# A change to a kernel

A Trainium2 kernel in raw Bass. Each change is traced through the code before it is run; then its result is given, and at the end why.

## The inputs

From the reference program:

~~~python
D_MODEL = 1024
BATCH = 1
SEQ = 1024
DEPTH = 1
HEAD_DIM = 64
N_DIFF_HEADS = 4
DIFF_V_DIM = 2 * HEAD_DIM
N_SB_HEADS = 8
DIFF_QK_WIDTH = N_DIFF_HEADS * 2 * HEAD_DIM
DIFF_V_WIDTH = N_DIFF_HEADS * DIFF_V_DIM
SB_WIDTH = N_SB_HEADS * HEAD_DIM
MIX_WIDTH = DIFF_V_WIDTH + SB_WIDTH
QKV_WIDTH = 2 * DIFF_QK_WIDTH + DIFF_V_WIDTH + 3 * SB_WIDTH
QKV_SPLITS = (DIFF_QK_WIDTH, 2 * DIFF_QK_WIDTH, 2 * DIFF_QK_WIDTH + DIFF_V_WIDTH,
              2 * DIFF_QK_WIDTH + DIFF_V_WIDTH + SB_WIDTH,
              2 * DIFF_QK_WIDTH + DIFF_V_WIDTH + 2 * SB_WIDTH)
D_FF = 2816
CONV_WIDTH = 3
N_BUCKETS = 32
MAX_DISTANCE = 128
Q_BLOCK = 128
RMS_EPS = 1e-6
N_Q_HEADS = 8
N_KV_HEADS = 2
WINDOW = 128
ATTN_BLOCK = WINDOW
ROPE_THETA = 10000.0
MLSTM_HEADS = 4
MLSTM_HEAD_DIM = 128
MLSTM_CHUNK = 64
CONV_WIDTH_2 = 4
D_FF_2 = -(-8 * D_MODEL // (3 * 256)) * 256
NORM_EPS = 1e-6
ATTN_Q_WIDTH = N_Q_HEADS * HEAD_DIM
ATTN_KV_WIDTH = N_KV_HEADS * HEAD_DIM
def setup_inputs(seed=0):
    out = dict(first_inputs(seed))
    for name, value in second_inputs(seed + 1).items():
        if name != "x":
            out[name + "_2"] = value
    return out
def setup_inputs(seed=0):
    import zlib
    import numpy as np
    out = dict(_drawn_inputs(seed))
    spreads = {}
    factors = {'lambda_q1': 3.807,
     'lambda_k1': 2.765,
     'lambda_q2': 36.486,
     'conv_b': 6.666,
     'b_ada_2': 2.702,
     'g_pre_mix_2': 3.89,
     'g_post_mix_2': 4.034,
     'conv_b_2': 64.0,
     'attn_sinks_2': 60.403,
     'mlstm_norm_w_2': 5.517,
     'g_pre_ffn_2': 3.221,
     'g_post_ffn_2': 4.134}
    for name, (base, spread) in spreads.items():
        noise = np.random.default_rng([zlib.crc32(name.encode()), seed]).standard_normal(out[name].shape)
        drawn = base * np.exp(spread * noise) if base else spread * noise
        out[name] = __import__('jax').numpy.asarray(drawn.astype(out[name].dtype))
    for name, factor in factors.items():
        out[name] = (out[name] * factor).astype(out[name].dtype)
    return out
~~~

## The kernel

This version passes the check below. Parts that the changes do not touch are left out, as marked.

~~~python
import math
from contextlib import ExitStack
from collections import namedtuple
import numpy as np
import concourse.bass as bass
from concourse import mybir
F32 = mybir.dt.float32
F32R = mybir.dt.float32r
I32 = mybir.dt.int32
ALU = mybir.AluOpType
ACT = mybir.ActivationFunctionType
AX = mybir.AxisListType.X
P = 128
S = 1024
D = 1024
HALF = 512
KT = D // P
NB = S // P
DFF = 2816
NJ = DFF // P
# ... lines 21 to 31 left out
NL, ND = NJ - 2, NJ - 3
N_QKV, N_WO, N_FFN, N_PROJ, N_GATE, N_EARLY, N_BR, N_OUT = 24, 15, 3 * NJ + 11, 23, 16, 8, 8, 16
C_QKV = 0
C_WO = C_QKV + N_QKV
C_FFN1 = C_WO + N_WO
# ... lines 37 to 41 left out
C_OUT = C_BR + N_BR
C_FFN2 = C_OUT + N_OUT
N_CHUNKS = C_FFN2 + N_FFN
RAW = 2
SL = 3
# ... lines 47 to 85 left out
def build(nc, A):
    ctx = ExitStack()
    with ctx:
        at = [-(-nc.sbuf_base // 32) * 32]
        def place(name, shape, dt=F32, offset=None):
            if offset is None:
                offset = at[0]
                at[0] += -(-4 * int(np.prod(shape[1:])) // 32) * 32
            return nc.alloc_sbuf_tensor_at(name, shape, dt, offset=offset, align_bytes=32)
        raw = place("raw", [P, RAW, 1024])
        wh = place("wh", [P, SL, 1024], F32R)
        wl = place("wl", [P, SL, 1024], F32R)
        HH_AT = at[0]
        hh = place("hh", [P, KT, S], F32R)
        hl = place("hl", [P, KT, S], F32R)
        hhf = place("hhf", [P, KT, S], F32, HH_AT)
        hlf = place("hlf", [P, KT, S], F32, HH_AT + 4 * KT * S)
        hh_read = hh[:].bitcast(F32)
        ARENA = 26 * S + 64
        ARENA_AT = at[0]
        arena = place("arena", [P, ARENA])
        ah = place("ah", [P, KT, S], F32R, ARENA_AT)
# ... lines 108 to 114 stand in the diff
        modc = place("modc", [P, 48])
        foldc = place("foldc", [P, 32])
        small = place("small", [P, P])
        dsm = place("dsm", [P, 64])
        ps = ctx.enter_context(nc.psum_tensor("ps", [P, 8 * HALF], F32))
        def T(n, k=1):
            return arena[:, n * S:(n + k) * S]
# ... lines 122 to 127 left out
        def bank(b, n=1):
            return ps[:, b * HALF:(b + n) * HALF]
# ... lines 130 to 145 left out
        gate0 gate1 b_sg b_a b_m b_s b_hi b_lo x2_in out_d
        """.split()
        Z = namedtuple("Semaphores", names)(*[ctx.enter_context(nc.semaphore(n)) for n in names])
        e_dram = nc.dram_tensor("e_scratch", (HD_DIFF, P, ONEHOT_W), F32, kind="Internal").ap()
# ... lines 150 to 155 stand in the diff
        strips = lambda t: [t[:, i * HALF:(i + 1) * HALF] for i in range(t.shape[1] // HALF)]
        NRM1 = NormBuffers(sq=strips(T(16, 2)) + strips(T(21, 2)), rstd=[bank(6), bank(7)], tmp=[[bank(4), bank(5)], strips(T(19, 2))], total=strips(T(23)))
        flat = lambda t: t.rearrange("p f t -> p (f t)")
        SPLIT_H = ([hh[:, f] for f in range(KT)], [hl[:, f] for f in range(KT)])
        SPLIT_A = ([ah[:, f] for f in range(KT)], [al[:, f] for f in range(KT)])
        JOBS, SB_JOBS = 8, 4
        Q_T, K_T = [T(0), T(2)], [T(1), T(3)]
        HV = [T(4 + r).rearrange("p (b n) -> p b n", b=NB) for r in range(2)]
        HVT = T(6)
        O1 = [T(7 + i) for i in range(JOBS)]
        S_U = [T(15), T(16), T(11)]
        S_B = [[T(17), T(18)], [T(19), T(20)]]
        S_AT = [[T(21), T(22)], [T(23), T(24)]]
# ... lines 169 to 222 left out
        def last_turn(s):
            side, lo, hi = turned(s)[-1]
# ... lines 225 to 244 left out
        GATED = [(gated[:, b, 0], gated[:, b, 1]) for b in range(2)]
        CG, CV = [T(20), T(21)], [T(22), T(23)]
# ... lines 247 to 272 left out
        def unit(group, u):
# ... lines 274 to 278 left out
        def unit_chunk(group, u, p):
            i, half = T_UNITS[u]
            c0 = (C_FFN1, C_FFN2)[group // 2]
            return (tail_at(c0) + 7 * half if group % 2 else c0 + 4 * half) + 2 * i + p
# ... lines 283 to 291 left out
        ML_SUBS = [(2 * h + c, h, c, k, max(0, (k - 4 * c) * P)) for h in range(HD_ML) for c in range(2)
# ... lines 293 to 338 left out
        B_G = [[arena[:, R4 + (2 * r + i) * S:R4 + (2 * r + i + 1) * S] for i in range(2)] for r in range(2)]
        B_T = [[arena[:, UNITS_AT + (2 * r + i) * S:UNITS_AT + (2 * r + i + 1) * S] for i in range(2)] for r in range(2)]
        def ffn_gate(c0, j):
            return c0 + 3 * j + 3
        def tail_at(c0):
# ... lines 344 to 349 stand in the diff
            def x_part(first, end, half, sem):
                sp.dma_start(X1.rearrange("p (f t) -> p f t", f=KT)[:, first:end, half_of(half)],
                             A.x.rearrange("f p t -> p f t")[:, first:end, half_of(half)]).then_inc(sem, 16)
            x_part(0, 4, 0, Z.x_in0)
            x_part(4, KT, 0, Z.x_in1)
            for c in range(RAW):
                sp.dma_start(raw[:, c], A.w[c]).then_inc((Z.raw0, Z.raw1)[c], 16)
            x_part(0, KT, 1, Z.x_in2)
            def load(c, s, n):
                sp.wait_ge(Z.split_done, n)
                sp.dma_start(raw[:, s], A.w[bass.ds(c, 1)].rearrange("a p n -> p (a n)")).then_inc(
                    (Z.raw0, Z.raw1)[s], 16)
            def weights(c):
                sp.wait_ge(Z.split_done, c - RAW + 1)
                sp.dma_start(raw[:, c % RAW], A.w[c]).then_inc((Z.raw0, Z.raw1)[c % RAW], 16)
            for c in range(RAW, 6 + RAW):
                weights(c)
            for s in range(FILL_STEPS):
                if s < 48:
                    if s == 0:
                        sp.wait_ge(Z.n_lo, 16)
                    else:
                        sp.wait_ge(Z.mod_acc, s)
                    sp.dma_start(MOD_IN, A.w_ada[s % 8, :, (s // 8) * 1024:(s // 8 + 1) * 1024]).then_inc(Z.mod_in, 16)
                for n in range(6, C_WO + SL):
# ... lines 375 to 386 stand in the diff
                pool.wait_ge((Z.raw0, Z.raw1)[r], loaded)
                pool.sem_inc(Z.pace, 1)
                pool.tensor_copy(wh[:, s], raw[:, r]).then_inc(Z.wt_hi, 1)
                pool.wait_ge(Z.wt_hi, n + 1)
                pool.tensor_tensor(wl[:, s], raw[:, r], wh[:, s].bitcast(F32), ALU.subtract).then_inc(Z.split_done, 1)
            for c in range(6):
                if c >= SL:
                    pool.wait_ge(Z.chunk_done, c - SL + 1)
                split(c % RAW, c % SL, 16 * (c // RAW + 1), c)
            def split_chunks(first, end):
                with pool.Fori(0, (end - first) // (RAW * SL)) as i:
                    for u in range(RAW * SL):
                        c = first + u
                        pool.wait_ge(Z.chunk_done, i * (RAW * SL) + (c - SL + 1))
                        split(c % RAW, c % SL, i * (16 * SL) + 16 * (c // RAW + 1), i * (RAW * SL) + c)
                for c in range(end - (end - first) % (RAW * SL), end):
                    pool.wait_ge(Z.chunk_done, c - SL + 1)
                    split(c % RAW, c % SL, 16 * (c // RAW + 1), c)
# ... lines 405 to 410 left out
            def o_split(i):
                pool.wait_ge(Z.o_norm, 2 * i + 2)
                pool.wait_ge(Z.d_w, A_N - NB - SB_N + i)
                pool.tensor_copy(hh[:, i], O1[i]).then_inc(Z.o_hi, 1)
                pool.wait_ge(Z.o_hi, i + 1)
                pool.tensor_tensor(hl[:, i], O1[i], hh_read[:, i], ALU.subtract).then_inc(Z.o_lo, 1)
            for s in range(FILL_STEPS):
# ... lines 418 to 420 left out
                for n in range(6, C_WO + SL):
                    if split_step(n) == s:
                        pool.wait_ge(Z.chunk_done, n - SL + 1)
                        split(n % RAW, n % SL, 16 * (n // RAW + 1), n)
# ... lines 425 to 431 stand in the diff
                    t = hhf[:, f, quarter(q)]
                    pool.tensor_tensor(t, Q_TMP[q][f // 2], t, ALU.add).then_inc(Z.q_px, 1)
        @block.tensor
        def _(pe):
            def product(out, slot, k, xh, xl, start, stop):
                w = slice(k * P, (k + 1) * P)
                pe.matmul(out, wh[:, slot, w], xh, start=start, stop=False)
                pe.matmul(out, wh[:, slot, w], xl, start=False, stop=False)
                return pe.matmul(out, wl[:, slot, w], xh, start=False, stop=stop)
# ... lines 441 to 491 left out
            def a_scores(s):
# ... lines 493 to 510 left out
                if i < SB_JOBS:
                    for side in range(2):
                        pe.matmul(bank(2 * side, 2)[:, w - P:w], masks[:, 0], masks[:, 1], start=False, stop=True,
                                  skip_group_check=True).then_inc(Z.z_full, 1)
            def a_turn(s, side, lo, hi):
                n = T_AT["a", s, side, lo]
                if job(s) < SB_JOBS:
                    pe.wait_ge(Z.s_a, 2 * s + side + 1)
                    src = S_B[side][s % 2]
                else:
                    pe.wait_ge(Z.d_w, s - SB_N + 1)
                    src = D_P0[s % 3]
# ... lines 523 to 567 left out
            for s in range(A_END):
# ... lines 569 to 579 left out
                for n, turn in enumerate(turning[1:]):
                    count = min(left, -(-left // (len(turning) - n)))
# ... lines 582 to 643 left out
            def last_quarters(c, gate_read, value_read):
                def down(q, f, i):
                    m = KT * q + f
                    if i == 0:
                        if m < 2:
                            pe.wait_ge(Z.t_y, 16 + T_BANK[0].index(Q_BANK[m]) + 1)
                        elif m < 4:
# ... lines 651 to 659 stand in the diff
                    last = product(bank(Q_BANK[m])[:, 0:QUARTER], (c + i) % SL, f, xh[:, quarter(q)], xl[:, quarter(q)], i == 0, i == 2)
                    if i == 2:
                        last.then_inc(Z.t_dn, 1)
                for i in range(3):
                    for f in range(4):
                        down(0, f, i)
# ... lines 666 to 677 left out
            def ffn(c0, use, x, act):
                fb = NL * use
                gate_free = (Z.g_cv, 2) if use == 0 else (Z.g_lin, 1)
                val_free = (Z.v_cv, 2) if use == 0 else (Z.f_prod, 1)
                gate_base, val_base = (0, 0) if use == 0 else (fb, fb)
                def up(j, c):
                    pe.wait_ge(Z.split_done, c + 1)
                    pe.wait_ge(gate_free[0], j * gate_free[1] + gate_base)
                    tile(slot_of[0], 0, x)
                    pe.wait_ge(Z.split_done, c + 2)
                    pe.wait_ge(val_free[0], j * val_free[1] + val_base)
                    tile(slot_of[1], 2, x)
                def down(j, b, c, slot):
                    pe.wait_ge(Z.split_done, c + 1)
                    pe.wait_ge(Z.a_lo, j + (fb + 1))
                    for o in range(16):
                        f, half = o % KT, o // KT
                        pe.wait_ge(Z.dn_free, j * 16 + (16 * ND * use + o + 1))
# ... lines 696 to 705 stand in the diff
                            pe.wait_ge(Z.n_lo, ready + k + 1)
                        last = product(bank(b), c % SL, k, x[0][k][:, half_of(half)], x[1][k][:, half_of(half)], k == 0, k == KT - 1)
# ... lines 708 to 730 left out
                pe.wait_ge(Z.split_done, c0 + 9)
                pe.wait_ge(Z.h_lo, 4 * head + 3)
                for o in range(16):
# ... lines 734 to 736 left out
                    elif o == 2:
                        gate_read(head, 2)
                    elif o == 3:
                        value_read(head, 2)
                    pe.wait_ge(Z.dn_free, 16 * ND * use + o + 1)
                    last = product(bank(4 + o % 4), (c0 + 8) % SL, f, act[0][0][:, t], act[0][1][:, t], True, True)
# ... lines 743 to 759 stand in the diff
                    for f in features:
                        if i == 0:
                            half_free(half, f)
                        last = product(bank(T_BANK[half][f]), c % SL, f, xh[:, half_of(half)], xl[:, half_of(half)], i == 0, i == 2)
# ... lines 764 to 767 left out
                def half_free(half, f):
                    b = T_BANK[half][f]
                    if half == 0 and f < 4:
                        pe.wait_ge(Z.dn_free, 16 * ND * (use + 1) + f + 1)
                    elif half == 0:
                        (gate_read, value_read)[b // 2](tail, b % 2)
                    elif f < 2:
# ... lines 775 to 777 left out
                    elif f < 4:
                        (gate_read, value_read)[f - 2](tail, 3)
                    elif f == 4:
# ... lines 781 to 789 stand in the diff
                low, high = range(4), range(4, KT)
                half_down(0, 0, range(KT))
                half_down(1, 0, low)
                half_down(2, 0, low)
# ... lines 794 to 799 stand in the diff
                gate_read(tail, 2)
                half_tile(tail, 3, 0)
# ... lines 802 to 883 left out
            def m_scores(s):
                w, h, c, k, lo = ML_SUBS[s]
# ... lines 886 to 925 left out
            def w_turn(n, g, jp):
# ... lines 927 to 934 left out
                blocks = range(4 * jp, 4 * jp + 4) if n else range(1, 8, 2)
# ... lines 936 to 970 left out
            for s in range(W_STEPS):
# ... lines 972 to 993 left out
                for i, turn in enumerate(turning[1:]):
                    count = -(-left // (len(turning) - i))
# ... lines 996 to 1021 left out
        def _(act):
# ... lines 1023 to 1092 left out
            def projected(use, y, x, split, shift, first_units):
# ... lines 1094 to 1163 left out
            def fill_out(n):
                i, kind, half = 1 + n // 6, n // 2 % 3, n % 2
                dst = (Q_T[i % 2], K_T[i % 2], HVT)[kind]
# ... lines 1167 to 1180 left out
            def turn_out(s, side, lo, hi):
                act.wait_ge(Z.t_full, T_AT["a", s, side, lo] + 1)
                dst = S_AT[side][s % 2] if job(s) < SB_JOBS else D_WT[s % 2]
# ... lines 1184 to 1189 left out
            def d_exp(s, m):
# ... lines 1191 to 1193 left out
                dst, i = D_P1[s % 2] if m else D_P0[s % 3], 2 * (s % 2) + m
# ... lines 1195 to 1277 left out
            def pace(sem, value):
                act.wait_ge(sem, value)
                act.sem_inc(Z.pace, 1)
# ... lines 1281 to 1497 left out
            def m_weights(steps):
                for s in steps:
                    w, h, c, k, lo = ML_SUBS[s]
# ... lines 1501 to 1610 left out
            def gates_load(f):
                if f >= 2:
                    act.wait_ge(Z.b_m, f - 1)
                act.dma_start(B_G[f % 2][0], sg_dram[4 + f]).then_inc((Z.gate0, Z.gate1)[f % 2], 16)
                act.dma_start(B_G[f % 2][1], sg_dram[12 + f]).then_inc((Z.gate0, Z.gate1)[f % 2], 16)
# ... lines 1616 to 1619 left out
            for f in range(KT):
                act.wait_ge((Z.gate0, Z.gate1)[f % 2], 32 * (f // 2 + 1))
                for i in range(2):
                    act.activation(B_G[f % 2][i], B_G[f % 2][i], ACT.Sigmoid).then_inc(Z.b_sg, 1)
                act.wait_ge(Z.b_s, f + 1)
                act.activation(SPLIT_A[0][f], B_T[f % 2][0], ACT.Copy).then_inc(Z.b_hi, 1)
                if f + 2 < KT:
                    gates_load(f + 2)
            act.preload_act_table_set("natural_log_exp_and_others")
# ... lines 1629 to 1656 stand in the diff
                              hhf[:, first:end, half_of(half)]).then_inc(Z.out_d, 16)
            YF2 = [hlf[:, f] for f in range(KT)]
# ... lines 1659 to 1693 left out
        def _(dve):
# ... lines 1695 to 1707 left out
                def add(f, half):
                    n, total = (KT - 1) * half + f, nrm.rstd[half]
                    dve.wait_ge(Z.n_sq, KT * half + f + 1)
                    if f > 1:
                        dve.wait_ge(Z.n_sum, n - 1)
                    dve.tensor_tensor(nrm.total[half] if f == KT - 1 else total, total, nrm.sq[f], ALU.add).then_inc(Z.n_sum, 1)
# ... lines 1714 to 1726 left out
                            add(f, 1)
            def tail_sum(use, y, half, f):
# ... lines 1729 to 1735 stand in the diff
                dve.wait_ge(Z.r_sq, KT * r + f + 1)
                if f > 1:
# ... lines 1738 to 1740 left out
            def post(use, y, x, gain, r, half, first=0, end=KT):
                t = half_of(half)
                def add(f):
                    dve.wait_ge(Z.f_y, 16 * use + KT * half + f + 1)
                    dve.tensor_tensor(x[f][:, t], post_tmp(use, f), x[f][:, t], ALU.add).then_inc(Z.f_x, 1)
# ... lines 1746 to 1748 left out
                if first == 0 and half and use < 3:
                    dve.wait_ge(Z.n_lo, 16 * (use + 1) + KT)
# ... lines 1751 to 1779 left out
            def unit_low(group, u):
                i, half, t, _, _ = unit(group, u)
                hi, lo = unit_gated(group, u)
                dve.wait_ge(Z.h_hi, 4 * group + u + 1)
                dve.tensor_tensor(lo[:, t], CV[i][:, t], hi[:, t].bitcast(F32), ALU.subtract).then_inc(Z.h_lo, 1)
            def projected(use, y, f_gain, x, n_gain, split, shift):
                r = 4 * use
                for half in range(2):
                    for f in range(1, KT):
                        running_add(r + 2 * half, half, f)
                    for f in range(KT):
                        post(use, y, x, f_gain, r + 2 * half, half, f, f + 1)
                        if f >= 2:
                            running_add(r + 2 * half + 1, half, f - 1)
                    running_add(r + 2 * half + 1, half, KT - 1)
                    norm(use + 1, x, n_gain, r + 2 * half + 1, split, shift, half)
# ... lines 1796 to 1916 left out
            def down_sums(y, j, use, c):
                dve.wait_ge(Z.dn_free, j * 16 + (16 * ND * use + 4))
                for o in range(16):
                    f, half = o % KT, o // KT
                    if o < 15:
                        dve.wait_ge(Z.dn_done, j * 15 + (15 * ND * use + o + 1))
                    else:
                        dve.wait_ge(Z.chunk_done, c + 1)
                    t = y[f][:, half * HALF:(half + 1) * HALF]
                    dve.tensor_tensor(t, bank(4 + o % 4), t, ALU.add).then_inc(Z.dn_free, 1)
# ... lines 1927 to 1935 left out
            def unit_taps(group, u, p):
# ... lines 1937 to 1939 left out
                src = bank(banks[p])
# ... lines 1941 to 2074 left out
            for n in range(N_PROJ):
# ... lines 2076 to 2109 left out
                if 14 <= n < 19:
                    i = n - 14
                    dst = T(i)
# ... lines 2113 to 2120 left out
            def m_diag(s):
                w, h, c, k, lo = ML_SUBS[s]
# ... lines 2123 to 2227 left out
            for f in range(KT):
# ... lines 2229 to 2233 left out
                dve.tensor_tensor(t, bank(4 * (f % 2), 2), B_G[f % 2][0], ALU.mult).then_inc(Z.b_a, 1)
                dve.tensor_tensor(u, bank(4 * (f % 2) + 2, 2), B_G[f % 2][1], ALU.mult).then_inc(Z.b_m, 1)
                dve.wait_ge(Z.b_a, f + 1)
                dve.wait_ge(Z.b_m, f + 1)
                dve.tensor_tensor(t, t, u, ALU.add).then_inc(Z.b_s, 1)
                dve.wait_ge(Z.b_hi, f + 1)
                dve.tensor_tensor(SPLIT_A[1][f], t, SPLIT_A[0][f].bitcast(F32), ALU.subtract).then_inc(Z.b_lo, 1)
            Y2t, X2t = [T(16 + f) for f in range(KT)], [hhf[:, f] for f in range(KT)]
            YF2 = [hlf[:, f] for f in range(KT)]
            dve.wait_ge(Z.x2_in, 16)
            projected(2, Y2t, lambda f: foldc[:, 16 + f:17 + f], X2t, lambda f: foldc[:, 24 + f:25 + f], SPLIT_A, 24)
            def ffn2_step(j, b, c, sums):
                sums()
                dve.wait_ge(Z.g_lin, j + (NL + 1))
                dve.wait_ge(Z.chunk_done, c + 2)
                dve.tensor_tensor(CV[b], bank(2, 2), CG[b], ALU.mult).then_inc(Z.f_prod, 1)
                dve.wait_ge(Z.a_hi, j + (NL + 1))
                dve.tensor_tensor(GATED[b][1], CV[b], GATED[b][0].bitcast(F32), ALU.subtract).then_inc(Z.a_lo, 1)
# ... lines 2252 to 2258 stand in the diff
                unit_low(2, u)
            product2(2, 3)
            down_first(YF2, 1, C_FFN2 + 8, 0, 4)
            unit_low(2, 3)
            dve.wait_ge(Z.h_lo, 12)
# ... lines 2264 to 2273 stand in the diff
                product2(3, u)
                unit_low(3, u)
            dve.wait_ge(Z.dn_free, 4 + 32 * ND)
            for f in range(KT):
                tail_sum(1, YF2, 0, f)
# ... lines 2279 to 2284 stand in the diff
            unit_low(3, 2)
            tail2_post(0, 6, KT)
# ... lines 2287 to 2305 left out
            def quarter_residual(q, f):
                dve.wait_ge(Z.f_y, Q_Y3 + KT * q + f + 1)
                t = X2t[f][:, quarter(q)]
# ... lines 2309 to 2311 left out
                if f >= 2:
                    quarter_add(f - 1)
# ... lines 2314 to 2319 stand in the diff
                    quarter_residual(0, f - 1)
                if f + 2 < KT:
# ... lines 2322 to 2339 left out
def kernel(**a):
# ... lines 2341 to 2345 left out
    part = lambda w, i: w[:, i * P:(i + 1) * P]
    qkv = chunks(np.concatenate([part(w, i) for three in ((sq, sk, sv), (dq, dk, dv)) for i in range(4) for w in three], axis=1), N_QKV)
    w_o = chunks(np.concatenate([a["w_o"][0][512:], a["w_o"][0][:512]], axis=0), KT)
    up = chunks(a["w_up"][0], 2 * NJ)
# ... lines 2350 to 2402 left out
~~~

## The check

Each version is built for the chip and then run in the instruction-level simulator with its race detector on. The run must end, and the outputs must be finite and agree with the reference within bounds. A version can fail by a data race, a semaphore race, a deadlock, NaN or inf, wrong values, a read of memory that it has not written, or a refusal by the build. The simulator fills memory that was never written with NaN and refuses most reads of bytes that still belong to an earlier tile.

## Change 1, to the kernel above

~~~diff
--- before.py
+++ after.py
@@ -108,7 +108,9 @@
         al = place("al", [P, KT, S], F32R, ARENA_AT + 4 * KT * S)
         gated = place("gated", [P, 2, 2, S], F32R, ARENA_AT + 4 * 16 * S)
         gated2 = place("gated2", [P, 2, S], F32R, ARENA_AT + 4 * 24 * S)
+        MASKS_AT = at[0]
         masks = place("masks", [P, 4, P], F32R)
+        weight_sum = place("weight_sum", [P, HALF], F32, MASKS_AT)
         cols = place("cols", [P, N_COLS])
         mats = place("mats", [P, N_KEPT])
         wsm = place("wsm", [P, 80])
@@ -150,6 +152,9 @@
         x2_dram = nc.dram_tensor("x2_scratch", (P, KT * S), F32, kind="Internal").ap()
         m_dram = nc.dram_tensor("m_scratch", (HD_ML, S), F32, kind="Internal").ap()
         sg_dram = nc.dram_tensor("gate_scratch", (20, P, S), F32, kind="Internal").ap()
+        Reused = namedtuple("Reused", "x_sum x_hi x_lo copied c_sum x2_out0 x2_out1 a21_out a21_in x2_in0 x2_in1")
+        R = Reused(x_sum=Z.b_a, x_hi=Z.b_hi, x_lo=Z.b_lo, copied=Z.b_sg, c_sum=Z.b_s, x2_out0=Z.x_in0, x2_out1=Z.x_in1,
+                   a21_out=Z.x_in2, a21_in=Z.mask_in, x2_in0=Z.x2_in, x2_in1=Z.tab)
         block = ctx.enter_context(nc.Block())
         X1 = T(8, 8)
         Y1 = T(0, 8)
@@ -344,6 +349,34 @@
             return c0 + 3 * NL + 3
         def half_of(half):
             return slice(half * HALF, (half + 1) * HALF)
+        ST_FIRST = 4
+        ST_N = NL - ST_FIRST
+        ST_UNITS, ST_BLOCKS = 9, 7
+        C_ST = ffn_gate(C_FFN2, ST_FIRST)
+        ST_DONE = NL + ST_FIRST
+        ST_LAST = ST_DONE + 2 * ST_N
+        def counted(c):
+            return c + (ST_UNITS - 3) * ST_N if c >= tail_at(C_FFN2) else c
+        def st_unit(n, i):
+            return n * ST_UNITS + (C_ST + i + 1)
+        def st_slot(n, i):
+            h = (2 * (C_ST % SL) + ST_UNITS * n + i) % (2 * SL)
+            return h // 2, h % 2
+        LO, HI = slice(0, HALF), slice(HALF, S)
+        S_F32 = [[hhf[:, i, LO] for i in range(4)], [hhf[:, i, HI] for i in range(4)],
+                 [hhf[:, 4 + i, LO] for i in range(4)], [hhf[:, 4 + i, HI] for i in range(4)]]
+        S_LOW = [[hh[:, i, LO] for i in range(4)], [hh[:, i, HI] for i in range(4)],
+                 [hh[:, 4 + i, LO] for i in range(4)], [hh[:, 4 + i, HI] for i in range(4)]]
+        S_HIGH = [[al[:, i, HI] for i in range(4)], [ah[:, i, HI] for i in range(4)],
+                  [gated2[:, i // 2, half_of(i % 2)] for i in range(4)], [gated[:, 0, i // 2, half_of(i % 2)] for i in range(4)]]
+        S_AT_HI = {2: 0, 1: 1, 0: 2, 3: 3}
+        A_BLOCK = {(r, q): [(ah[:, 4 * q + i, half_of(r)], al[:, 4 * q + i, half_of(r)]) for i in range(4)]
+                   for r, q in ((0, 0), (0, 1), (1, 0), (1, 1))}
+        S_BLOCK = [[(S_HIGH[m][i], S_LOW[m][i]) for i in range(4)] for m in range(4)]
+        ST_GATE, ST_SUM, ST_SUM7, ST_COPY = T(20), T(22)[:, LO], T(22)[:, HI], T(23)[:, LO]
+        A21_DRAM = [sg_dram[0:4, :, half_of(i)].rearrange("f p t -> p f t") for i in range(2)]
+        A21 = [a[:, 0:4, HI].bitcast(F32) for a in (ah, al)]
+        x2_half = lambda half: (x2_dram.rearrange("p (f t) -> p f t", f=KT)[:, :, half_of(half)], hhf[:, :, half_of(half)])
         BY_HALF = [(f, half) for half in range(2) for f in range(KT)]
         @block.sync
         def _(sp):
@@ -375,12 +408,37 @@
                     if split_step(n) == s:
                         weights(n + RAW)
             first = C_WO + SL + RAW
-            loops = (N_CHUNKS - first) // RAW
+            loops = (C_ST + 2 - first) // RAW
             with sp.Fori(0, loops) as i:
                 for s in range(RAW):
                     load(i * RAW + (first + s), (first + s) % RAW, i * RAW + (first + s - 1))
-            for c in range(first + loops * RAW, N_CHUNKS):
+            for c in range(first + loops * RAW, C_ST + 2):
                 weights(c)
+            sp.wait_ge(Z.split_done, st_unit(0, 5))
+            sp.dma_start(raw[:, C_ST % RAW], A.w[C_ST + 2]).then_inc((Z.raw0, Z.raw1)[C_ST % RAW], 16)
+            def st_load(n, u):
+                c, r = n * 3 + C_ST, (C_ST + 3 * u) % RAW
+                load(c, r, n * ST_UNITS + (st_unit(0, 6) - ST_UNITS))
+                load(c + 1, 1 - r, n * ST_UNITS + (st_unit(0, 8) - ST_UNITS))
+                load(c + 2, r, n * ST_UNITS + st_unit(0, 5))
+            with sp.Fori(0, (ST_N - 2) // 2) as i:
+                for u in range(2):
+                    st_load(i * 2 + (1 + u), 1 + u)
+            last = ST_N - 1
+            for c in range(3 * last, 3 * last + 3):
+                sp.wait_ge(Z.split_done, (st_unit(last - 1, 6), st_unit(last - 1, 8), st_unit(last, 5))[c - 3 * last])
+                sp.dma_start(raw[:, (C_ST + c) % RAW], A.w[C_ST + c]).then_inc((Z.raw0, Z.raw1)[(C_ST + c) % RAW], 16)
+            for c in range(tail_at(C_FFN2), N_CHUNKS):
+                n = c - tail_at(C_FFN2)
+                sp.wait_ge(Z.split_done, (st_unit(last, 6), st_unit(last, 8))[n] if n < RAW else counted(c) - RAW + 1)
+                sp.dma_start(raw[:, c % RAW], A.w[c]).then_inc((Z.raw0, Z.raw1)[c % RAW], 16)
+                if n == 0:
+                    sp.wait_ge(Z.chunk_done, st_unit(last, 6))
+                    for i in range(2):
+                        sp.dma_start(A21[i], A21_DRAM[i]).then_inc(R.a21_in, 16)
+                elif n in (2, 3):
+                    dram, x2 = x2_half(n - 2)
+                    sp.dma_start(x2, dram).then_inc((R.x2_in0, R.x2_in1)[n - 2], 16)
         @block.gpsimd
         def _(pool):
             def split(r, s, loaded, n):
@@ -425,7 +483,101 @@
             pool.wait_ge(Z.chunk_done, N_QKV)
             for i in range(JOBS - 1):
                 o_split(i)
-            split_chunks(C_WO + SL, N_CHUNKS)
+            def split_chunk(c):
+                pool.wait_ge(Z.chunk_done, counted(c) - SL + 1)
+                split(c % RAW, c % SL, 16 * (c // RAW + 1), c)
+            def x_sums(phase):
+                for i in range(4):
+                    n = 4 * phase + i
+                    (s1, s2, s3, s4), strip = [t[i] for t in S_F32], S_F32
+                    a = [[(t[i][0].bitcast(F32), t[i][1].bitcast(F32)) for t in (A_BLOCK[r, 0], A_BLOCK[r, 1])] for r in range(2)]
+                    dst, p, q, op = ((s1, *a[1][1], ALU.add), (s3, *a[1][0], ALU.add), (s1, s1, s3, ALU.add), (s2, *a[0][0], ALU.add),
+                                     (s3, s2, s3, ALU.subtract), (s2, s1, s2, ALU.subtract), (s4, *a[0][1], ALU.add),
+                                     (s4, s4, s2, ALU.subtract))[phase]
+                    if n == 0:
+                        pool.wait_ge(Z.n_lo, 64)
+                        pool.wait_ge(R.x2_out0, 32)
+                    if phase == 3 and i == 0:
+                        pool.wait_ge(R.x2_out1, 32)
+                    if phase in (2, 4, 5, 7):
+                        pool.wait_ge(R.x_sum, KT + n - 3)
+                    pool.tensor_tensor(dst, p, q, op).then_inc(R.x_sum, 1)
+            def x_low(m):
+                for i in range(4):
+                    n = KT + 4 * S_AT_HI[m] + i
+                    pool.wait_ge(R.x_hi, n + 1)
+                    pool.tensor_tensor(S_LOW[m][i], S_F32[m][i], S_HIGH[m][i].bitcast(F32), ALU.subtract).then_inc(R.x_lo, 1)
+            split_chunks(C_WO + SL, C_FFN2 + 10)
+            for c, phases in ((10, (0, 1, 2)), (11, (3, 4)), (12, ()), (13, (5, 6)), (14, (7,))):
+                for phase in phases:
+                    x_sums(phase)
+                split_chunk(C_FFN2 + c)
+            x_low(2)
+            def st_split(n, u, between=None):
+                g, v = (C_ST + 3 * u) % RAW, (C_ST + 3 * u + 1) % RAW
+                loads = lambda k: n * 3 + (C_ST + k)
+                raws = (Z.raw0, Z.raw1)
+                b11, b21, b12, b22 = raw[:, g, LO], raw[:, g, HI], raw[:, v, LO], raw[:, v, HI]
+                ops, units = n * 13 + C_ST, n * ST_UNITS + C_ST
+                def part(i, src, hi_count, first_use=None):
+                    slot, at_half = st_slot(u, i)
+                    w = slice(at_half * HALF, (at_half + 1) * HALF)
+                    if isinstance(n, int) and n == 0 and i < 6:
+                        pool.wait_ge(Z.chunk_done, C_ST - 2 + i // 2)
+                    else:
+                        pool.wait_ge(Z.chunk_done, units + (i - 5))
+                    pool.sem_inc(Z.pace, 1)
+                    pool.tensor_copy(wh[:, slot, w], src).then_inc(Z.wt_hi, 1)
+                    pool.wait_ge(Z.wt_hi, ops + hi_count)
+                    pool.tensor_tensor(wl[:, slot, w], src, wh[:, slot, w].bitcast(F32), ALU.subtract).then_inc(Z.split_done, 1)
+                def weight_add(dst, p, q, splits, count):
+                    pool.wait_ge(Z.split_done, units + splits)
+                    pool.wait_ge(Z.wt_hi, ops + count)
+                    pool.tensor_tensor(dst, p, q, ALU.subtract).then_inc(Z.wt_hi, 1)
+                def arrived(k):
+                    r, c = (C_ST + 3 * u + k) % RAW, C_ST + 3 * u + k
+                    if isinstance(n, int):
+                        pool.wait_ge(raws[r], 16 * ((C_ST + 3 * n + k) // RAW + 1))
+                    else:
+                        pool.wait_ge(raws[r], (n - u) * 24 + 16 * (c // RAW + 1))
+                arrived(0)
+                part(0, b11, 1)
+                arrived(1)
+                weight_add(b11, b12, b11, 1, 1)
+                weight_add(b12, b22, b12, 1, 2)
+                pool.wait_ge(Z.wt_hi, ops + 3)
+                part(1, b12, 4)
+                weight_add(weight_sum[:], b22, b11, 2, 4)
+                if between:
+                    between(1)
+                pool.wait_ge(Z.wt_hi, ops + 5)
+                part(2, weight_sum[:], 6)
+                part(3, b21, 7)
+                if between:
+                    between(0)
+                weight_add(b21, b21, weight_sum[:], 4, 7)
+                part(4, b11, 9)
+                part(5, b21, 10)
+                if between:
+                    between(3)
+                part(6, b22, 11)
+                arrived(2)
+                part(7, raw[:, g, LO], 12)
+                part(8, raw[:, g, HI], 13)
+            st_split(0, 0, x_low)
+            st_split(1, 1)
+            with pool.Fori(0, (ST_N - 2) // 2) as i:
+                for u in range(2):
+                    st_split(i * 2 + (2 + u), u)
+            for c in range(tail_at(C_FFN2), N_CHUNKS):
+                n = (c - tail_at(C_FFN2)) + 13 * ST_N + C_ST
+                pool.wait_ge(Z.chunk_done, counted(c) - SL + 1)
+                pool.wait_ge((Z.raw0, Z.raw1)[c % RAW], 16 * (c // RAW + 1))
+                pool.sem_inc(Z.pace, 1)
+                pool.tensor_copy(wh[:, c % SL], raw[:, c % RAW]).then_inc(Z.wt_hi, 1)
+                pool.wait_ge(Z.wt_hi, n + 1)
+                pool.tensor_tensor(wl[:, c % SL], raw[:, c % RAW], wh[:, c % SL].bitcast(F32), ALU.subtract).then_inc(Z.split_done, 1)
+            pool.wait_ge(R.x2_in1, 64)
             for q in range(2):
                 for f in range(1, KT, 2):
                     pool.wait_ge(Z.f_y, Q_Y3 + KT * q + f + 1)
@@ -651,9 +803,9 @@
                             (gate_read, value_read)[m - 2](3, 3)
                         else:
                             pe.wait_ge(Z.t_y, Q_Y + m - 3)
-                    pe.wait_ge(Z.split_done, c + i + 1)
+                    pe.wait_ge(Z.split_done, counted(c + i) + 1)
                     if i == 0:
-                        pe.wait_ge(Z.a_lo, 2 * NL)
+                        pe.wait_ge(Z.a_lo, ST_LAST)
                     else:
                         pe.wait_ge(Z.h_lo, 14 + i)
                     xh, xl = T_DOWN[i]
@@ -696,10 +848,51 @@
                         t = slice(half * HALF, (half + 1) * HALF)
                         last = product(bank(4 + o % 4), slot, f, act[b][0][:, t], act[b][1][:, t], True, True)
                         last.then_inc(Z.dn_done if o < 15 else Z.chunk_done, 1)
+                def st_up(n, u):
+                    def block_product(i, b, blocks, start):
+                        slot, at_half = st_slot(u, i)
+                        pe.wait_ge(Z.split_done, st_unit(n, i))
+                        for k in range(4):
+                            w = slice(at_half * HALF + k * P, at_half * HALF + (k + 1) * P)
+                            xh, xl = blocks[k]
+                            pe.matmul(bank(b), wh[:, slot, w], xh, start=start and k == 0, stop=False, skip_group_check=True)
+                            pe.matmul(bank(b), wh[:, slot, w], xl, start=False, stop=False, skip_group_check=True)
+                            last = pe.matmul(bank(b), wl[:, slot, w], xh, start=False, stop=(k == 3), skip_group_check=True)
+                        last.then_inc(Z.chunk_done, 1)
+                    def sums_ready(m):
+                        if isinstance(n, int) and n == 0:
+                            pe.wait_ge(R.x_lo, KT + 4 * S_AT_HI[m] + 4)
+                    pe.wait_ge(Z.g_lin, n * 2 + ST_DONE)
+                    block_product(0, 0, A_BLOCK[0, 0], True)
+                    pe.wait_ge(Z.f_prod, n * 2 + ST_DONE)
+                    sums_ready(2)
+                    block_product(1, 3, S_BLOCK[2], True)
+                    pe.wait_ge(Z.a_lo, n * 2 + ST_DONE)
+                    sums_ready(1)
+                    block_product(2, 1, S_BLOCK[1], True)
+                    pe.wait_ge(R.copied, n + (2 * KT + 1))
+                    block_product(3, 0, A_BLOCK[0, 1], False)
+                    sums_ready(0)
+                    block_product(4, 2, S_BLOCK[0], True)
+                    pe.wait_ge(R.c_sum, n * 5 + (KT + 2))
+                    block_product(5, 3, A_BLOCK[1, 1], False)
+                    sums_ready(3)
+                    pe.wait_ge(R.c_sum, n * 5 + (KT + 3))
+                    block_product(6, 2, S_BLOCK[3], False)
+                def st_down(n, u):
+                    for o in range(16):
+                        f, half = o % KT, o // KT
+                        if o in (0, 4):
+                            pe.wait_ge(Z.split_done, st_unit(n, ST_BLOCKS + o // 4))
+                        pe.wait_ge(Z.dn_free, n * 16 + (16 * (ST_FIRST - 1) + 16 * ND + o + 1))
+                        slot, at_half = st_slot(u, ST_BLOCKS + f // 4)
+                        last = product(bank(4 + o % 4), slot, 4 * at_half + f % 4, GATED[1][0][:, half_of(half)],
+                                       GATED[1][1][:, half_of(half)], True, True)
+                        last.then_inc(Z.chunk_done if o in (11, 15) else Z.dn_done, 1)
                 head, tail, r0 = 2 * use, 2 * use + 1, 8 * use
                 def half_tile(group, u, p, mean=None, ready=None):
                     c = unit_chunk(group, u, p)
-                    pe.wait_ge(Z.split_done, c + 1)
+                    pe.wait_ge(Z.split_done, counted(c) + 1)
                     half, b = T_UNITS[u][1], U_BANKS[group][u][p]
                     for k in range(KT):
                         if ready is not None:
@@ -743,17 +936,30 @@
                     last.then_inc(Z.dn_done if o < 15 else Z.chunk_done, 1)
                 slot_of = [c0 % SL, (c0 + 1) % SL]
                 down_slot = (c0 + 2) % SL
-                with pe.Fori(0, (NL - 2) // 2) as i:
-                    for u in range(2):
-                        c = i * 6 + ffn_gate(c0, 2 + u)
-                        up(i * 2 + (2 + u), c)
-                        down(i * 2 + (1 + u), 1 - u, c + 2, down_slot)
+                if use == 0:
+                    with pe.Fori(0, (NL - 2) // 2) as i:
+                        for u in range(2):
+                            c = i * 6 + ffn_gate(c0, 2 + u)
+                            up(i * 2 + (2 + u), c)
+                            down(i * 2 + (1 + u), 1 - u, c + 2, down_slot)
+                else:
+                    for j in range(2, ST_FIRST):
+                        up(j, ffn_gate(c0, j))
+                        down(j - 1, (j - 1) % 2, ffn_gate(c0, j) + 2, down_slot)
+                    st_up(0, 0)
+                    st_down(0, 0)
+                    st_up(1, 1)
+                    st_down(1, 1)
+                    with pe.Fori(0, (ST_N - 2) // 2) as i:
+                        for u in range(2):
+                            st_up(i * 2 + (2 + u), u)
+                            st_down(i * 2 + (2 + u), u)
                 ct = tail_at(c0)
                 def half_down(i, half, features):
                     c = ct + 7 * half + 4 + i
-                    pe.wait_ge(Z.split_done, c + 1)
+                    pe.wait_ge(Z.split_done, counted(c) + 1)
                     if i == 0:
-                        pe.wait_ge(Z.a_lo, NL * (use + 1))
+                        pe.wait_ge(Z.a_lo, ST_LAST if use else NL)
                     else:
                         pe.wait_ge(Z.h_lo, 4 * tail + 2 * half + i)
                     xh, xl = T_DOWN[i]
@@ -781,9 +987,15 @@
                         pe.wait_ge(Z.f_y, 16 * (1 + 2 * use) + KT)
                     else:
                         pe.wait_ge(Z.t_y, 16 * use + KT + f - 4)
-                pe.wait_ge(gate_free[0], NL * gate_free[1] + gate_base)
+                if use:
+                    pe.wait_ge(Z.g_lin, ST_LAST)
+                else:
+                    pe.wait_ge(gate_free[0], NL * gate_free[1])
                 half_tile(tail, 0, 0)
-                pe.wait_ge(val_free[0], NL * val_free[1] + val_base)
+                if use:
+                    pe.wait_ge(Z.a_lo, ST_LAST)
+                else:
+                    pe.wait_ge(val_free[0], NL * val_free[1])
                 half_tile(tail, 0, 1)
                 half_tile(tail, 1, 0)
                 half_tile(tail, 1, 1)
@@ -794,6 +1006,8 @@
                 half_down(1, 0, high)
                 half_down(2, 0, high)
                 pe.wait_ge(Z.t_y, 16 * use + 3)
+                if use:
+                    pe.wait_ge(R.a21_in, 48)
                 half_tile(tail, 2, 0, (3, r0 + 4, 0))
                 pe.wait_ge(Z.t_y, 16 * use + 4)
                 half_tile(tail, 2, 1)
@@ -1629,28 +1843,67 @@
             act.wait_ge(Z.chunk_done, C_OUT)
             act.dma_start(hhf[:].rearrange("p f t -> p (f t)"), x2_dram).then_inc(Z.x2_in, 16)
             Y2t, X2t = [T(16 + f) for f in range(KT)], [hhf[:, f] for f in range(KT)]
-            projected(2, Y2t, X2t, SPLIT_A, 24, lambda n: None)
+            def x2_store(half, sem):
+                dram, x2 = x2_half(half)
+                act.dma_start(dram, x2).then_inc(sem, 16)
+            projected(2, Y2t, X2t, SPLIT_A, 24, lambda n: x2_store(0, R.x2_out0) if n == 0 else None)
+            x2_store(1, R.x2_out1)
             def gate2(group, u):
                 i, half, t, b, _ = unit(group, u)
-                act.wait_ge(Z.chunk_done, unit_chunk(group, u, 0) + 1)
+                act.wait_ge(Z.chunk_done, counted(unit_chunk(group, u, 0)) + 1)
                 if group == 3 and half == 0:
-                    act.wait_ge(Z.f_prod, 2 * NL - 1 + i)
+                    act.wait_ge(Z.f_prod, ST_LAST)
                 act.activation(CG[i][:, t], bank(b), ACT.Silu).then_inc(Z.h_gl, 1)
             for u in range(4):
                 gate2(2, u)
                 unit_high(2, u)
+                if u == 2:
+                    act.wait_ge(Z.n_lo, 64)
+                    for i in range(2):
+                        act.dma_start(A21_DRAM[i], A21[i]).then_inc(R.a21_out, 16)
             act.wait_ge(Z.h_hi, 12)
             act.sem_inc(Z.g_lin, 2)
             act.sem_inc(Z.a_hi, 2)
-            def ffn2_step(j, b, c):
-                pace(Z.chunk_done, c + 1)
-                pace(Z.f_prod, j + (NL - 1))
-                act.activation(CG[b], bank(0, 2), ACT.Silu).then_inc(Z.g_lin, 1)
-                pace(Z.f_prod, j + (NL + 1))
-                act.activation(GATED[b][0], CV[b], ACT.Copy).then_inc(Z.a_hi, 1)
-            with act.Fori(0, (NL - 2) // 2) as i:
-                for u in range(2):
-                    ffn2_step(i * 2 + (2 + u), u, i * 6 + ffn_gate(C_FFN2, 2 + u))
+            def silu2(j):
+                act.wait_ge(Z.chunk_done, ffn_gate(C_FFN2, j) + 1)
+                act.wait_ge(Z.f_prod, j + (NL - 1))
+                act.activation(CG[j % 2], bank(0, 2), ACT.Silu).then_inc(Z.g_lin, 1)
+            def high2(j):
+                act.wait_ge(Z.f_prod, j + (NL + 1))
+                act.activation(GATED[j % 2][0], CV[j % 2], ACT.Copy).then_inc(Z.a_hi, 1)
+            def x_high(m):
+                for i in range(4):
+                    act.wait_ge(R.x_sum, KT + (12, 24, 20, 32)[m] - 3 + i)
+                    act.activation(S_HIGH[m][i], S_F32[m][i], ACT.Copy).then_inc(R.x_hi, 1)
+            silu2(2)
+            high2(2)
+            x_high(2)
+            silu2(3)
+            act.wait_ge(Z.chunk_done, ffn_gate(C_FFN2, 3) + 2)
+            act.wait_ge(R.a21_out, 48)
+            x_high(1)
+            x_high(0)
+            act.wait_ge(Z.chunk_done, C_ST)
+            x_high(3)
+            high2(3)
+            def st_step(n):
+                pace(Z.chunk_done, st_unit(n, 0))
+                pace(Z.a_hi, n * 2 + ST_DONE)
+                pace(R.c_sum, n * 5 + KT)
+                act.activation(ST_COPY, bank(0), ACT.Copy).then_inc(R.copied, 1)
+                pace(Z.chunk_done, st_unit(n, 3))
+                pace(Z.f_prod, n * 2 + ST_DONE)
+                act.activation(ST_GATE[:, LO], bank(0), ACT.Silu).then_inc(Z.g_lin, 1)
+                pace(R.c_sum, n * 5 + (KT + 4))
+                act.activation(ST_GATE[:, HI], bank(3), ACT.Silu).then_inc(Z.g_lin, 1)
+                pace(Z.f_prod, n * 2 + (ST_DONE + 1))
+                pace(Z.dn_done, n * 14 + (15 * (ND + ST_FIRST - 1) + 8))
+                act.activation(GATED[1][0][:, LO], bank(2), ACT.Copy).then_inc(Z.a_hi, 1)
+                pace(Z.f_prod, n * 2 + (ST_DONE + 2))
+                pace(Z.chunk_done, st_unit(n, 8))
+                act.activation(GATED[1][0][:, HI], bank(1), ACT.Copy).then_inc(Z.a_hi, 1)
+            with act.Fori(0, ST_N) as i:
+                st_step(i)
             def store(half, first, end):
                 act.wait_ge(Z.f_x, 48 + KT * half + end)
                 act.dma_start(A.out.rearrange("f p t -> p f t")[:, first:end, half_of(half)],
@@ -1729,7 +1982,7 @@
                 if f < KT - 1:
                     dve.wait_ge(Z.t_dn, (KT - 1) * (2 * use + half) + f + 1)
                 else:
-                    dve.wait_ge(Z.chunk_done, tail_at((C_FFN1, C_FFN2)[use]) + 7 + 7 * half)
+                    dve.wait_ge(Z.chunk_done, counted(tail_at((C_FFN1, C_FFN2)[use]) + 6 + 7 * half) + 1)
                 t = y[f][:, half_of(half)]
                 dve.tensor_tensor(t, bank(T_BANK[half][f]), t, ALU.add).then_inc(Z.t_y, 1)
             def running_add(r, half, f):
@@ -2252,7 +2505,7 @@
             def product2(group, u):
                 i, half, t, _, b = unit(group, u)
                 dve.wait_ge(Z.h_gl, 4 * group + u + 1)
-                dve.wait_ge(Z.chunk_done, unit_chunk(group, u, 1) + 1)
+                dve.wait_ge(Z.chunk_done, counted(unit_chunk(group, u, 1)) + 1)
                 dve.tensor_tensor(CV[i][:, t], bank(b), CG[i][:, t], ALU.mult).then_inc(Z.h_prod, 1)
             for u in range(3):
                 product2(2, u)
@@ -2264,10 +2517,41 @@
             dve.sem_inc(Z.f_prod, 2)
             dve.sem_inc(Z.a_lo, 2)
             down_first(YF2, 1, C_FFN2 + 8, 4, 16)
-            with dve.Fori(0, (NL - 2) // 2) as i:
-                for u in range(2):
-                    c = i * 6 + ffn_gate(C_FFN2, 2 + u)
-                    ffn2_step(i * 2 + (2 + u), u, c, lambda: down_sums(YF2, i * 2 + (1 + u), 1, c + 2))
+            for j in range(2, ST_FIRST):
+                c = ffn_gate(C_FFN2, j)
+                ffn2_step(j, j % 2, c, lambda: down_sums(YF2, j - 1, 1, c + 2))
+            def st_step(n):
+                def add(dst, p, q, unit, sums):
+                    dve.wait_ge(Z.chunk_done, st_unit(n, unit))
+                    if sums:
+                        dve.wait_ge(R.c_sum, n * 5 + (KT + sums))
+                    dve.tensor_tensor(dst, p, q, ALU.add).then_inc(R.c_sum, 1)
+                dve.wait_ge(R.copied, n + (2 * KT + 1))
+                add(ST_SUM, bank(1), ST_COPY, 2, 0)
+                add(ST_SUM7, bank(3), ST_SUM, 2, 1)
+                add(bank(1), bank(2), ST_SUM7, 4, 2)
+                add(bank(3), bank(3), ST_SUM, 5, 0)
+                add(bank(2), bank(2), ST_SUM, 6, 3)
+                dve.wait_ge(R.c_sum, n * 5 + (KT + 5))
+                dve.wait_ge(Z.g_lin, n * 2 + (ST_DONE + 1))
+                dve.tensor_tensor(bank(2), bank(2), ST_GATE[:, LO], ALU.mult).then_inc(Z.f_prod, 1)
+                dve.wait_ge(Z.g_lin, n * 2 + (ST_DONE + 2))
+                dve.tensor_tensor(bank(1), bank(1), ST_GATE[:, HI], ALU.mult).then_inc(Z.f_prod, 1)
+                dve.wait_ge(Z.dn_free, n * 16 + (16 * (ND + ST_FIRST - 1) + 4))
+                for o in range(16):
+                    f, half = o % KT, o // KT
+                    if o in (11, 15):
+                        dve.wait_ge(Z.chunk_done, st_unit(n, ST_BLOCKS + o // 15))
+                    else:
+                        dve.wait_ge(Z.dn_done, n * 14 + (15 * (ND + ST_FIRST - 1) + o + (1 if o < 11 else 0)))
+                    t = YF2[f][:, half_of(half)]
+                    dve.tensor_tensor(t, bank(4 + o % 4), t, ALU.add).then_inc(Z.dn_free, 1)
+                for half, b in ((0, 2), (1, 1)):
+                    hi, lo = GATED[1]
+                    dve.wait_ge(Z.a_hi, n * 2 + (ST_DONE + half + 1))
+                    dve.tensor_tensor(lo[:, half_of(half)], bank(b), hi[:, half_of(half)].bitcast(F32), ALU.subtract).then_inc(Z.a_lo, 1)
+            with dve.Fori(0, ST_N) as i:
+                st_step(i)
             def tail2_post(half, first, end):
                 post(3, YF2, X2t, lambda f: modc[:, 40 + f:41 + f], 12 + half, half, first, end)
             for u in range(2):
@@ -2279,6 +2563,7 @@
                 if f >= 2:
                     running_add(12, 0, f - 1)
             running_add(12, 0, KT - 1)
+            dve.wait_ge(R.x2_in0, 32)
             tail2_post(0, 0, 4)
             product2(3, 2)
             tail2_post(0, 4, 6)
@@ -2314,6 +2599,7 @@
             quarter_add(KT - 1)
             quarter_sum(1, 0)
             quarter_sum(1, 1)
+            dve.wait_ge(R.x2_in1, 64)
             for f in range(KT):
                 quarter_scale(0, f)
                 if f % 2:
~~~

### Trace

1. Hunks in order.
- `weight_sum` [P,512] is placed on the bytes of `masks`.
- `Reused` names old semaphores: b_a, b_hi, b_lo, b_sg, b_s, x_in0..2, mask_in, x2_in, tab.
- New constants, unit/slot maps, S blocks in `hhf`/`hh`, `al`/`ah`, `gated2`, `gated`; `ST_GATE`, `ST_SUM`, `ST_SUM7`, `ST_COPY` in T(20), T(22), T(23).
- SP: new load order, A21 and x2 reloads.
- Pool: x sums, low parts, `st_split`, tail split.
- PE: `st_up` (banks 0-3), `st_down` (banks 4-7), adjusted tail waits.
- ACT: x2 and A21 stores, `silu2`, `high2`, `x_high`, `st_step`.
- DVE: two peeled steps, `st_step`, new waits.

2. Constants. NL=20, ND=19, ST_N=16. The chunk bases run 24, 39, 116, ..., with C_OUT=179 and C_FFN2=195. C_ST=210, tail=258, ST_DONE=24, ST_LAST=56. 16 steps of 9 units give chunk_done 210+144=354, and `counted(258)`=258+96=354. This agrees.

3. Weight slots. `st_slot(0,0)`: h=0, slot 0 half 0; unit 6 gives h=0 again. `part` waits `units + (i - 5)`, meaning the unit six earlier is done. For n=0, i=0,1 wait 208 (chunk 207, slot 0), i=2,3 wait 209, i=4,5 wait 210. Tail chunk 258 goes to slot 0, whose last units are 138 and 139, done at 350; its wait is 352. Chunk 260 waits 354 and needs 354. Closed.

4. Raw buffers. The fixed loads end at chunk 211. Chunk 212 goes to raw[0] after split_done 216, which is after units 4 and 5 read b11 and b21. For n=1, chunk 213 goes to raw[1] after unit (0,6), 214 to raw[0] after (0,8), 215 to raw[1] after (1,5). The loop covers n=1..14, and n=15 is explicit. `arrived` uses (n-u)*24, which is 16 times half of 3(n-u). Closed.

5. Pool weight arithmetic. wt_hi rises by 13 per step. T1=b12-b11 (count 2), T3=b22-b12 (3), T3 copy (4), T2=b22-T1 (5), copies 6 and 7, b21-T2 (8), copies 9..13. Each consumer waits the count of its producer; part 4 waits 9 before part 5 reads b21. Closed. Whether `masks` is read after this point lies in left-out lines.

6. X sums. Phases give S1=A21+A22, S3=A11-A21, S2=S1-A11, S4=A12-S2. Phase 2, n=8: wait KT+5, so phases 0 and 1 for i=0 are done. Phase 5, n=20: wait KT+17, so phase 4 has read s2. `x_high` waits 9, 21, 17, 29 past KT for m=0,1,2,3, matching the final phases. x_low order 2,1,0,3 matches `S_AT_HI`. Closed.

7. Does `x_high` overwrite data still needed? m=1 and m=0 write A21's bytes: ACT waits chunk_done for the value chunk of j=3, and `a21_out` 48 for the DRAM copy. m=3 writes GATED[0] after chunk_done 210, the end of `down(2)`. Pool's phase 1 reads precede the awaited sums. Closed on the printed lines.

8. Algebra in PSUM. Bank 0: P1, then +P2, is gate half 0. ST_SUM=P6+P1, ST_SUM7=P7+ST_SUM. bank 1=P5+ST_SUM7 is value half 1. bank 3=(P7-P4)+ST_SUM is gate half 1. bank 2=(P5+P3)+ST_SUM is value half 0. Each DVE add has at most one PSUM input. Unit 5 waits c_sum +2 and unit 6 waits +3, so the mid-group reads finish before PE writes again. Per the Trainium skill's PSUM page, a later matmul without the first flag adds where the written bit is set, and DVE writes do not alter it. Values and banks agree.

9. Deadlock in the first step? Unit 1 needs x_lo for m=2, given by ACT after `high2(2)`. Unit 2 needs a_lo 24, from DVE after `high2(3)`. ACT reaches `high2(3)` after chunk_done 210, which needs only a_lo 23. Pool's part 6 waits chunk_done 211, unit 0, which needs only g_lin 24 and split_done 211. No cycle.

10. First use of the reused arena strips. `CG, CV = [T(20), T(21)], [T(22), T(23)]`, so CV[1]=T(23), and `ST_COPY = T(23)[:,LO]`. Who still reads CV[1] when ACT first writes ST_COPY?
DVE `ffn2_step(3, 1, ...)` ends with wait a_hi 3+21=24, then `dve.tensor_tensor(GATED[b][1], CV[b], GATED[b][0]..., ALU.subtract).then_inc(Z.a_lo, 1)`. That reads all of T(23) and takes a_lo to 24.
ACT runs `high2(3)`, which takes a_hi to 24, then `st_step(0)`: `pace(Z.chunk_done, st_unit(n, 0))` is 211; `pace(Z.a_hi, n * 2 + ST_DONE)` is 24; `pace(R.c_sum, n * 5 + KT)` is 8; then `act.activation(ST_COPY, bank(0), ACT.Copy)`.

11. Does one of those three waits imply a_lo 24? a_hi 24 is ACT's own increment, and it is the very one that releases the DVE subtraction. c_sum 8 was reached in the branch merge, where b_s counted 8. chunk_done 211 is PE's unit 0. Before it, `st_up(0,0)` waits only `Z.g_lin` 24 and split_done 211; the last a_lo wait ahead of it on PE is `down(2)`, value 23. `pe.wait_ge(Z.a_lo, n * 2 + ST_DONE)` stands before unit 2, after unit 0 has posted. Split 211 on Pool waits chunk_done 208 and raw data, plus x_hi for m=2, none of which follows the j=3 subtraction. So no edge runs from the DVE read of T(23)[LO] to the ACT write.

12. Is the overlap real in time? ACT delays `high2(3)` behind `x_high(3)` and chunk_done 210, while PE can run unit 0 meanwhile. When a_hi reaches 24, DVE starts its 1024-column subtraction and ACT can start the copy into the first 512 columns. The Trainium skill's overview says engines are independent and only semaphores order them. This is a write against an unordered read.

13. Later steps: for n=1, c_sum 13 orders ST_COPY behind all adds of step 0, so only the first trip is exposed. ST_GATE[LO] has f_prod 24 and ST_SUM is DVE's own strip. GATED[1] writes in `st_step` wait dn_done or chunk_done (LO half at 15*22+14n+8, HI half after unit 8). These close.

14. Tail and restores. A21 reload follows chunk_done of unit (15,6), the last user of the S blocks in step 15, and PE waits a21_in 48. x2 reloads issue after tail split waits, and DVE and Pool wait x2_in0 32 and x2_in1 64; the bases of mask_in and tab are in left-out lines.

15. Weighing. Arithmetic, slots and counts hold. The fault is ACT's first ST_COPY write over CV[1] while DVE may still read it, an ordering missing on every schedule, so the race detector should report it before any wrong number. The unseen base counts and the last use of `masks` are lesser risks. Forecast: data race.

Verdict before the run: it fails with a data race (chance of passing: 10 in 100).

### Result

The version failed with a data race.

~~~text
RaceCondition: Single-core race (core 0)
WRITE(arena_56) without proper synchronization with prior op READ(arena_56) which is DVE instruction #1774, but this WRITE is only synchronized with DVE instructions through #1773.
Prior Instruction I-17742 : DVE TensorTensor wait:S[a_hi]>=24 out=[dt.float32r@gated_59_set+3072:[[4096, 128], [1, 1024]]] in=[dt.float32@arena_56_set+23552:[[26688, 128], [1, 1024]], dt.float32@gated_59_set+2048:[[4096, 128], [1, 1024]]] op=AluOpType.subtract  update:S[a_lo]++1
Current Instruction I-14290 : ACT Activation out=[dt.float32@arena_56_set+23552:[[26688, 128], [1, 512]]] in=[dt.float32@ps_set:[[4096, 128], [1, 512]], 0, 1, 0] func=ActivationFunctionType.Copy  update:S[b_sg]++1
~~~

## Trying a fix

Steps 10 to 12 found this: DVE #1774 reads CV[1] at arena_56+23552 and posts a_lo 24, while ACT I-14290 writes ST_COPY there. The repair has to supply the missing a_lo wait, ahead of that write in `st_step`.

~~~diff
--- before.py
+++ after.py
@@ -1889,5 +1889,5 @@
             def st_step(n):
                 pace(Z.chunk_done, st_unit(n, 0))
-                pace(Z.a_hi, n * 2 + ST_DONE)
+                pace(Z.a_lo, n * 2 + ST_DONE)
                 pace(R.c_sum, n * 5 + KT)
                 act.activation(ST_COPY, bank(0), ACT.Copy).then_inc(R.copied, 1)
~~~

The a_lo wait of 24 + 2n orders the copy after DVE's last subtraction, which itself waited for the same a_hi count, so the replaced wait stays implied. DVE posts that count before it waits for `R.copied`, so no cycle arises. The number of pace increments is unchanged. The other first writes to T(20) and T(22) have printed waits. The remaining risk is a second fault hidden until now, such as the reuse of `masks` or a semaphore base in left-out lines. Chance of passing: 73 in 100.

The patched version passed the check.

The pass confirms that the missing a_lo wait was the fault the check met; the patched version was not run on a chip. The patch cures it, but only trip n=0 needs the new order. In trips 1 to 15 the copy of bank 0 now also waits for the previous step's subtractions, giving up that overlap. A single wait for a_lo `ST_DONE` on ACT before `act.Fori(0, ST_N)` would be narrower.

## Why change 1 failed

The rule that decides the case comes from the message and from the Trainium skill's overview: engines run in parallel, and unsynchronised access to the same memory is a real hazard. A writer on another engine has to be ordered after the end of the read, by a wait on a count that the reader raises when it has finished or on one that is raised only after that.

Before the change ACT needed no such wait for `CV[b]` here. ACT's `ffn2_step` wrote `CG[b]` and `GATED[b][0]`, and DVE wrote `CV[b]` itself. A chip could be harmed too, since the low part of the gated tile could be computed from overwritten values; how often was not measured.

The trace in hindsight. The forecast was right. Steps 10 and 11 decided it, and their finding holds.

Step 9 is false in "needs only a_lo 23": chunk_done 210 also needs split_done 210 and, at o=15 of `down(2)`, dn_free 32+304+16=352. The same step says that x_lo for m=2 is "given by ACT"; ACT raises only x_hi, in `x_high(2)`, and Pool's `x_low(2)` raises x_lo. Its finding of no cycle does not depend on either slip.

Step 13 calls ST_SUM "DVE's own strip", but T(22) is also `CV[0]`, which ACT reads in `high2(2)`. That read is ordered by DVE's wait for a_hi 23 in `ffn2_step(2, ...)`, so the step's conclusion stands.

Step 5 left the last read of `masks`, and step 14 the bases of mask_in and tab, to left-out lines. The failing run settles none of these; the patched version's pass settles them for the simulator.

To carry over. When a change gives an old strip a new name, find the strip's last reader and check that the new writer is ordered after that read, by program order within the engine where that is enough, by the reader's own increment, or by a count raised only after it. A wait on a count that the writer's own engine raised, and that merely starts the reader, does not order the write after the read.
